# A change to a kernel

A Trainium2 kernel in Tile for eight cores. Each change is traced through the code before it is run; then its result is given, and at the end why.

## The inputs

From the reference program:

~~~python
D_MODEL = 1024
BATCH = 1
SEQ = 512
DEPTH = 2
CTX_LEN = 256
GRID_W = 64
HEAD_DIM = 64
FOURIER_W = 256
FOURIER_GROUPS = 4
ATTN_HEADS = 6
ATTN_KV_HEADS = 2
ATTN_GROUP = ATTN_HEADS // ATTN_KV_HEADS
ATTN_W = ATTN_HEADS * HEAD_DIM
KV_W = ATTN_KV_HEADS * HEAD_DIM
RWKV_HEADS = 6
RWKV_W = RWKV_HEADS * HEAD_DIM
MIX_W = FOURIER_W + ATTN_W + RWKV_W
WINDOW = 128
BLOCK = 128
ROPE_BASE = 10000.0
DECAY_LORA = 64
ICLR_LORA = 64
GATE_LORA = 128
CONV_W = 3
FFN_DIM = 2752
N_MOD = 9
NORM_EPS = 1e-6
GN_EPS = 64e-5
IN_WIDTHS = (FOURIER_W, ATTN_W, KV_W, KV_W, RWKV_W, RWKV_W, RWKV_W, DECAY_LORA, DECAY_LORA, ICLR_LORA, ICLR_LORA, GATE_LORA)
IN_W = FOURIER_W + ATTN_W + 2 * KV_W + 3 * RWKV_W + 2 * DECAY_LORA + 2 * ICLR_LORA + GATE_LORA
kernel_name = 'hybrid_fourier_swa_rwkv7_prefix_dit'
_drawn_inputs = setup_float32
def setup_float32(seed: int = 0) -> dict:
    key = jax.random.key(0)
    ks = jax.random.split(key, 32)
    L, D, F = DEPTH, D_MODEL, FFN_DIM
    f32 = jnp.float32
    def nrm(i, shape, scale):
        return jax.random.normal(ks[i], shape, f32) * scale
    return {
        'x': nrm(0, (BATCH, SEQ, D), 1.0),
        'c': nrm(1, (BATCH, D), 1.0),
        'ctx': nrm(2, (BATCH, CTX_LEN, D), 1.0),
        'c_ctx': nrm(3, (D,), 1.0),
        'mod_w': nrm(4, (L, D, N_MOD * D), 0.5 * D ** -0.5),
        'mod_b': nrm(5, (L, N_MOD * D), 0.02),
        'norm_g': 1.0 + nrm(6, (L, 6, D), 0.05),
        'ffn1_wi': nrm(7, (L, D, 2 * F), D ** -0.5),
        'ffn1_wo': nrm(8, (L, F, D), F ** -0.5),
        'mix_w_in': nrm(9, (L, D, IN_W), D ** -0.5),
        'mix_w_out': nrm(10, (L, MIX_W, D), MIX_W ** -0.5),
        'attn_sink': nrm(11, (L, ATTN_HEADS), 0.5),
        'rwkv_conv': nrm(12, (L, CONV_W, 3 * RWKV_W), 0.2).at[:, CONV_W // 2].add(1.0),
        'rwkv_w0': jax.random.uniform(ks[13], (L, 2, RWKV_W), f32, -6.0, 1.0),
        'rwkv_w2': nrm(14, (L, 2, DECAY_LORA, RWKV_W), 0.1),
        'rwkv_a0': nrm(15, (L, 2, RWKV_W), 0.5),
        'rwkv_a2': nrm(16, (L, 2, ICLR_LORA, RWKV_W), 0.5 * ICLR_LORA ** -0.5),
        'rwkv_g2': nrm(17, (L, GATE_LORA, RWKV_W), GATE_LORA ** -0.5),
        'rwkv_k_k': 0.85 + nrm(18, (L, RWKV_W), 0.05),
        'rwkv_k_a': 1.0 + nrm(19, (L, RWKV_W), 0.05),
        'rwkv_r_k': nrm(20, (L, RWKV_HEADS, HEAD_DIM), 0.1),
        'rwkv_ln_g': 1.0 + nrm(21, (L, RWKV_W), 0.05),
        'rwkv_ln_b': nrm(22, (L, RWKV_W), 0.02),
        'ffn2_wi': nrm(23, (L, D, 2 * F), D ** -0.5),
        'ffn2_wo': nrm(24, (L, F, D), F ** -0.5),
    }
def setup_float32(seed=0):
    import zlib
    import numpy as np
    out = dict(_drawn_inputs(seed))
    spreads = {}
    factors = {'attn_sink': 64.0,
     'rwkv_w2': 4.426,
     'rwkv_k_k': 15.117,
     'rwkv_k_a': 3.852,
     'rwkv_ln_g': 13.609,
     'rwkv_ln_b': 33.991}
    for name, (base, spread) in spreads.items():
        noise = np.random.default_rng([zlib.crc32(name.encode()), seed]).standard_normal(out[name].shape)
        drawn = base * np.exp(spread * noise) if base else spread * noise
        out[name] = jnp.asarray(drawn.astype(out[name].dtype))
    for name, factor in factors.items():
        out[name] = (out[name] * factor).astype(out[name].dtype)
    return out
def setup_inputs():
    return {k: jnp.asarray(v).astype(jnp.bfloat16) for k, v in setup_float32(0).items()}
~~~

## The kernel

This version passes the check below. Parts that the changes do not touch are left out, as marked.

~~~python
import numpy as np
import ml_dtypes
import concourse.bass as bass
from concourse import mybir
from concourse.kernels.custom_comms import mesh
F32 = mybir.dt.float32
BF = mybir.dt.bfloat16
ALU = mybir.AluOpType
ACT = mybir.ActivationFunctionType
AX = mybir.AxisListType
G8 = [list(range(8))]
AXES = ("core_a", "core_b", "hbm")
# ... lines 13 to 31 left out
def _consts():
# ... lines 33 to 39 left out
    st = [same & lt, same & lt.T]
# ... lines 41 to 62 left out
    pm = np.zeros((128, 128), np.float32)
# ... lines 64 to 66 left out
    rope = np.zeros((8, 128, 2, 2, 96), np.float32)
    for r in range(8):
        ang = np.zeros((128, 96))
        for dd in range(128):
            f = dd % 32
            if f < 16:
                ang[dd, :64] = r * inv[f]
            else:
                ang[dd, :64] = np.arange(64) * inv[f - 16]
        sg = np.where(d % 64 < 32, -1.0, 1.0)[:, None]
        co, si = np.cos(ang), np.sin(ang) * sg
# ... lines 78 to 90 stand in the diff
        ql = np.arange(64) + 64 * r
        qc = np.arange(32) + 32 * r
        for R in range(8):
            kl = np.arange(64) + 64 * R
            kc = np.arange(32) + 32 * R
            th = 2 * np.pi * ((kl[:, None] * ql[None]) % 512) / 512
            df[r, :64, R, 0:64] = np.cos(th) / np.sqrt(512)
            df[r, :64, R, 96:160] = np.sin(th) / np.sqrt(512)
            th = 2 * np.pi * ((kc[:, None] * qc[None]) % 256) / 256
            df[r, 64:, R, 64:96] = np.cos(th) / np.sqrt(256)
            df[r, 64:, R, 160:192] = np.sin(th) / np.sqrt(256)
    c["dft"] = _bf(df.astype(np.float32))
    f = np.arange(64)
    th = 2 * np.pi * ((f[:, None] * f[None]) % 64) / 64
    cd = np.zeros((128, 2, 128))
# ... lines 106 to 108 left out
    c["cd"] = _bf(cd.astype(np.float32))
# ... lines 110 to 122 left out
class _Kern:
    def __init__(self, tc, ins, outs):
        self.tc, self.nc, self.ins, self.outs = tc, tc.nc, ins, outs
        self.flip = 0
    def ps(self, shape, dt=F32, tag="ps"):
        return self.psum.tile(shape, dt, name=tag, tag=tag, bufs={"ps": 5, "at": 2, "atp": 1}[tag])
    def after(self, dma, inst):
        if inst is not None:
            self.tc.add_manual_dep(dma.ins, inst.ins.name, mybir.DependencyInfo(mybir.DependencyClass.Sync, mybir.DependencyReason.DATA), reason="pace")
        return dma
    def load(self, out, in_):
        d = self.nc.sync.dma_start(out=out, in_=in_)
        self.after(d, self.gate)
        return d
    def feed(self, inst, n=1):
        self.gate = inst
# ... lines 139 to 145 left out
    def copy(self, out, in_):
        self.flip ^= 1
        if self.flip:
            self.nc.scalar.copy(out, in_)
        else:
            self.nc.vector.tensor_copy(out, in_)
    def acopy(self, out, in_):
        self.nc.scalar.copy(out, in_)
    def vcopy(self, out, in_):
        self.nc.vector.tensor_copy(out, in_)
    def tt(self, out, a, b, op, eng=None):
        (eng or self.nc.vector).tensor_tensor(out=out, in0=a, in1=b, op=op)
    def stt(self, out, a, s, b, op0, op1):
        self.nc.vector.scalar_tensor_tensor(out=out, in0=a, scalar=s, in1=b, op0=op0, op1=op1)
    def mm(self, out, lhsT, rhs, start=True, stop=True):
        return self.nc.tensor.matmul(out, lhsT, rhs, start=start, stop=stop)
# ... lines 162 to 164 left out
        nc.scalar.activation(tmp, x, ACT.Exp, scale=-1.0)
        nc.scalar.activation(tmp, tmp, ACT.Ln, bias=self.b_one[0:n])
        nc.scalar.activation(out, tmp, ACT.Exp, scale=-1.0)
    def run(self):
        tc, nc, ins = self.tc, self.nc, self.ins
        self.gate = None
# ... lines 171 to 173 left out
        with tc.sbuf_pool(name="cst", bufs=1) as cst, tc.sbuf_pool(name="wts", bufs=2) as wts, \
# ... lines 175 to 178 left out
            with tc.sbuf_pool(name="ffnA", bufs=1, reuse_waits="tile") as p:
                self.rounds([self.ffn_in(0, 0, c, p) for c in range(3)])
                rest = self.ffn(0, 0, p, [], lambda c: self.chain(self.ffn_post(0, 0, c), self.mix_in(0, c)))
                self.drain(rest)
            self.mixer(0)
            with tc.sbuf_pool(name="ffnB", bufs=1, reuse_waits="tile") as p:
# ... lines 185 to 187 left out
                self.drain(rest)
            self.mixer(1)
            with tc.sbuf_pool(name="ffnC", bufs=1, reuse_waits="tile") as p:
                self.rounds([self.chain(self.mix_post(1, c), self.ffn_in(1, 1, c, p)) for c in range(2)])
                rest = self.ffn(1, 1, p, [], lambda c: self.chain(self.ffn_post(1, 1, c), self.final(c, p)))
                self.drain(rest)
# ... lines 194 to 198 left out
    def step(g):
        if g is not None:
            next(g, None)
    @staticmethod
    def drain(gens):
        for g in gens:
            for _ in g:
                pass
# ... lines 207 to 218 left out
    def setup(self):
        tc, nc, ins, cst = self.tc, self.nc, self.ins, self.cst
# ... lines 221 to 224 left out
        C = {}
        mpc = tc.sbuf_pool(name="modp", bufs=1)
        mp = mpc.__enter__()
# ... lines 228 to 249 left out
        self.C = C
        ld("ident")
        self.ident = C["ident"]
# ... lines 253 to 258 left out
        self.b_eps, self.b_gn, self.b_one = bia[:, 0:1], bia[:, 1:2], bia[:, 2:3]
# ... lines 260 to 266 left out
        self.RhT = cst.tile([128, 12, 96], BF, name="RhT")
        nc.gpsimd.memset(self.RhT[:], 0.0)
        self.xs = [cst.tile([128, 8, 32], F32, name="x%d" % c) for c in range(3)]
        pt = self.ps([128, 8, 96], BF)
        for k in range(8):
            nc.tensor.transpose(pt[:, k, :], xt[:, k * 128:(k + 1) * 128], self.ident[0:96, 0:96])
        for c in range(3):
            self.copy(self.xs[c][:], pt[:, :, 32 * c:32 * c + 32])
        pr = self.ps([128, 2, 128], BF)
        for i in range(2):
            nc.tensor.transpose(pr[:, i, :], rows[:, i, :], self.ident[:])
        rT = cst.tile([128, 2, 128], F32, name="rT")
        nc.vector.tensor_copy(rT[:], pr[:])
        self.gT = rT[:, 0, 0:96].rearrange("p (l g k) -> p l g k", l=2, g=6)
        self.mbT = rT[:, 1, 16:34].rearrange("p (l t) -> p l t", l=2)
        self.convT = rT[:, 1, 34:88].rearrange("p (l m) -> p l m", l=2)
        cT = rT[:, 1, 0:16]
        th = cst.tile([128, 16], F32, name="cth")
        self.sigmoid(th[:], cT, th[:])
        scT = self.scT = cst.tile([128, 8, 2], BF, name="scT")
        self.tt(scT[:].rearrange("p k c -> p c k"), th[:].rearrange("p (c k) -> p c k", c=2), cT.rearrange("p (c k) -> p c k", c=2), ALU.mult)
        self.modA = cst.tile([128, L, 3, 8, 2], F32, name="modA")
        self.modB = cst.tile([128, L, 3, 8, 2], F32, name="modB")
# ... lines 290 to 297 stand in the diff
        nc.gpsimd.memset(self.lw2[:], 0.0)
        self.la2 = cst.tile([128, 2, 384], BF, name="la2")
        nc.gpsimd.memset(self.la2[:], 0.0)
# ... lines 301 to 307 stand in the diff
        mpc.__exit__(None, None, None)
        self.ld, self.arrs = ld, arrs
    def mods(self, l, mw, stream):
# ... lines 311 to 318 stand in the diff
        self.msend = nc.vector.tensor_tensor(out=msend[:].rearrange("p (t c) -> p t c", c=2), in0=pm[:],
                                             in1=self.mbT[:, l, :].unsqueeze(2).to_broadcast([128, 9, 2]), op=ALU.add)
        mall = mp.tile([128, 8, 18], F32, name="mall")
        self.gather(mall[:], msend[:], stream)
        mv = mall[:].rearrange("p r f -> p (r f)").rearrange("p (i k c) -> p i k c", i=9, k=8)
        for j in range(3):
            gp = self.gT[:, l, 2 * j, :].unsqueeze(2).to_broadcast([128, 8, 2])
            gq = self.gT[:, l, 2 * j + 1, :].unsqueeze(2).to_broadcast([128, 8, 2])
            self.stt(self.modA[:, l, j], mv[:, 3 * j + 1], 1.0, gp, ALU.add, ALU.mult)
            nc.vector.tensor_copy(self.modB[:, l, j], mv[:, 3 * j])
            self.stt(self.modC[:, l, j], mv[:, 3 * j + 2], 0.5 if j != 1 else 1.0, gq, ALU.mult, ALU.mult)
    def rstd_of(self, c, pieces):
        nc, pool = self.nc, self.nrm
        sq = pool.tile([128, 8, 32], BF, name="nsq%d" % c, tag="nsq%d" % c)
        for k0, h in pieces:
            nc.scalar.activation(sq[:, k0:k0 + h.shape[1], :], h, ACT.Square)
        yield
# ... lines 336 to 352 left out
    def postnorm(self, l, j, c, pieces):
        x = self.xs[c]
        oc = self.nrm.tile([128, 8, 32], F32, name="noc%d" % c, tag="nxa%d" % c)
# ... lines 356 to 367 left out
    def load_ffn(self, l, which):
        nc, ins, pid = self.nc, self.ins, self.pid
        nm = "ffn1" if which == 0 else "ffn2"
# ... lines 371 to 389 left out
    def ffn(self, l, which, p, pend, make_tail):
        tc, nc, ins = self.tc, self.nc, self.ins
# ... lines 392 to 411 left out
        def W(c, d2s):
            for d2 in d2s:
                if d2 == 0:
                    send[c] = p.tile([128, 8, 8, 32], BF, name="send%d" % c)
                po = self.ps([128, 2, 8, 32], tag="at")
# ... lines 417 to 426 left out
        st = self.step
# ... lines 428 to 435 left out
        with tc.manual_schedule(engines={mybir.EngineType.PE}):
            if pend:
# ... lines 438 to 440 left out
                self.drain(pend)
# ... lines 442 to 445 left out
            if n == 3:
# ... lines 447 to 450 left out
                self.drain(t[0:1])
            else:
                st(t[0]); W(1, (0, 1)); st(t[0]); W(1, (2, 3)); st(t[0])
                self.drain(t[0:1])
        return t[1:]
    def ffn_post(self, l, which, c):
        po = self.ps([128, 8, 32])
# ... lines 458 to 461 left out
    def load_mix(self, l):
        src = self.ins["mix_w_in"][l].rearrange("(k p) f -> p k f", p=128)
        def w(k):
            if k == 0:
                self.w_in = self.wmix.tile([128, 8, IN_W], BF, name="w_in", offset=0)
            self.load(self.w_in[:, k], src[:, k])
        return [lambda k=k: w(k) for k in range(8)] + [lambda: self.load_mix_small(l)]
    def load_mix_small(self, l):
        nc, ins = self.nc, self.ins
        for z in range(2):
            self.load(self.lw2[64 * z:64 * z + 64, z, :], ins["rwkv_w2"][l, z])
            self.load(self.la2[64 * z:64 * z + 64, z, :], ins["rwkv_a2"][l, z])
        self.load(self.lb[0:1, 0, :], ins["rwkv_w0"][l:l + 1].rearrange("o z c -> o (z c)"))
        self.load(self.lb[0:1, 1, :], ins["rwkv_a0"][l:l + 1].rearrange("o z c -> o (z c)"))
        g2 = self.wmix.tile([128, 384], BF, name="g2", offset=55296)
        self.load(g2[:], ins["rwkv_g2"][l])
        pr = self.wmix.tile([96, 5, 384], BF, name="prow", offset=56064)
        for i, k in enumerate(("rwkv_k_k", "rwkv_k_a", "rwkv_r_k", "rwkv_ln_g", "rwkv_ln_b")):
            a = ins[k][l:l + 1]
# ... lines 481 to 490 stand in the diff
                                           in1=self.convT[:, l, :].unsqueeze(2).to_broadcast([128, 27, 128]), op=ALU.mult), self.gate)
        self.diag = diag
    def load_wout(self, l):
        wo = self.wmix.tile([128, 8, D], BF, name="w_out", offset=38912)
        src = self.ins["mix_w_out"][l].rearrange("(k p) f -> p k f", p=128)
        for kk in range(2):
            self.load(wo[:, 4 * kk:4 * kk + 4], src[:, 4 * kk:4 * kk + 4])
        self.w_out = wo
    def mixer(self, l):
        tc, nc, C = self.tc, self.nc, self.C
        ident = self.ident
        w = self.w_in
        with tc.sbuf_pool(name="mix%d" % l, bufs=1) as p:
            h = self.hm
            def proj(ps_ap, cols):
                for k in range(8):
                    self.mm(ps_ap, cols(k), h[:, k, 0:96], k == 0, k == 7)
# ... lines 508 to 510 left out
            ball = p.tile([128, 8, 32], BF, name="ball")
# ... lines 512 to 548 left out
            self.mm(pp[:].rearrange("p t q -> p (t q)"), C["perm"][:], qs[:].rearrange("p t q -> p (t q)"))
            qr = p.tile([128, 4, 96], F32, name="qr")
            t2 = p.tile([128, 4, 96], F32, name="qr2")
            rope = C["rope"]
            nc.gpsimd.tensor_tensor(out=qr[:, 0:3], in0=qs[:, 0:3], in1=rope[:, 0, 0:1, :].to_broadcast([128, 3, 96]), op=ALU.mult)
            nc.gpsimd.tensor_tensor(out=qr[:, 3:4], in0=qs[:, 3:4], in1=rope[:, 0, 1:2, :], op=ALU.mult)
            self.tt(t2[:, 0:3], pp[:, 0:3], rope[:, 1, 0:1, :].to_broadcast([128, 3, 96]), ALU.mult)
            self.tt(t2[:, 3:4], pp[:, 3:4], rope[:, 1, 1:2, :], ALU.mult)
            kT = p.tile([128, 96], BF, name="kTs")
            self.tt(kT[:], qr[:, 3], t2[:, 3], ALU.add)
            kall = p.tile([128, 8, 96], BF, name="kall")
            fvall = p.tile([96, 8, 384], BF, name="fvall")
            with tc.collective(replica_groups=G8, shared_outs=[kall[:], fvall[:]], sems=2, stream="kv") as cc:
                s2, s3 = cc.sems
                i2 = cc.remote_dma_broadcast_einops(kall[:], kT[:], remote_sem=s2, repeat="R p f -> S p R f")
                i3 = cc.remote_dma_broadcast_einops(fvall[:], fvs[:], remote_sem=s3, repeat="R p f -> S p R f")
# ... lines 565 to 592 stand in the diff
        pz = self.ps([128, 2, 192], tag="at")
        for ft in range(2):
            for R in range(8):
                self.mm(pz[:, ft, :], fvall[:, R, ft * 128:(ft + 1) * 128], C["dft"][:, R, :], R == 0, R == 7)
        cz = p.tile([128, 2, 192], BF, name="cz")
        nc.scalar.copy(cz[:], pz[:])
        py = self.ps([128, 2, 96], tag="at")
        for ft in range(2):
# ... lines 601 to 660 stand in the diff
        pl = self.ps([128, 3, 96])
        for i, o in enumerate((O_LW, O_LA, O_G)):
            proj(pl[:, i, :], lambda k, o=o: w[:, k, o:o + 128])
        lw_in = p.tile([128, 96], BF, name="lw_in")
        nc.scalar.activation(lw_in[:], pl[:, 0, :], ACT.Tanh)
        la_in = p.tile([128, 96], BF, name="la_in")
        nc.scalar.copy(la_in[:], pl[:, 1, :])
        tg = p.tile([128, 96], F32, name="lg_t")
        nc.scalar.activation(tg[:], pl[:, 2, :], ACT.Tanh, scale=0.5)
        lg_in = p.tile([128, 96], BF, name="lg_in")
        nc.vector.tensor_scalar(out=lg_in[:], in0=tg[:], scalar1=0.5, scalar2=0.5, op0=ALU.mult, op1=ALU.add)
        self.lo = (lw_in, la_in, lg_in)
    def lora_mid(self, p):
        nc = self.nc
        lw_in, la_in, lg_in = self.lo
# ... lines 676 to 688 left out
        cst = -0.5 * float(np.exp(-0.5))
# ... lines 690 to 692 left out
        gate = p.tile([96, 384], BF, name="gate")
        nc.scalar.copy(gate[:], pg[:])
        self.lo = (lw, at_, gate)
    def rwkv_decay(self, p, l):
        nc, C = self.nc, self.C
        pr = self.prow
        lw, at_, gate = self.lo
# ... lines 700 to 723 left out
        Dg = p.tile([128, 12, 64], F32, name="Dg")
# ... lines 725 to 742 left out
        self.dec = (Pin, Pex, naP, Pinv, naE, Pend, gate, Dg)
    def rwkv_conv(self, p, zp):
        tc, nc, C = self.tc, self.nc, self.C
        ident = self.ident
        id96 = ident[0:96, 0:96]
        pr = self.prow
        Pin, Pex, naP, mP, naE, mE, gate, Dg = self.dec
        diag = self.diag
        rkv = p.tile([96, 3, 384], BF, name="rkv")
        for q in (1, 0, 2):
            pc = self.ps([96, 384])
            for t3 in range(3):
                t = q * 3 + t3
                for j in range(3):
                    self.gate = self.mm(pc[0:64, t3 * 128:(t3 + 1) * 128], zp[:, t, j:j + 64], diag[:, j * 9 + t, :], j == 0, j == 2)
                for j in range(3):
# ... lines 759 to 764 stand in the diff
        id96 = ident[0:96, 0:96]
# ... lines 766 to 772 stand in the diff
        nc.scalar.activation(sq[:], kkr[:], ACT.Square)
        ss = p.tile([96, 6], F32, name="kkss")
        nc.vector.tensor_reduce(out=ss[:], in_=sq[:].rearrange("p (h d) -> p h d", h=6), axis=AX.X, op=ALU.add)
        nc.vector.tensor_scalar(out=ss[:], in0=ss[:], scalar1=1e-24, scalar2=None, op0=ALU.max)
        rn = p.tile([96, 6], F32, name="kkrn")
        nc.gpsimd.tensor_tensor(out=rn[:], in0=ss[:], in1=self.nhalf[0:96, 0:1].to_broadcast([96, 6]), op=ALU.pow)
        def v2(t):
            return t.rearrange("p (z c) -> p z c", z=2)
        def bz(t):
            return t.unsqueeze(1).to_broadcast([96, 2, 384])
        at = p.tile([96, 768], BF, name="at")
        rt = p.tile([96, 768], BF, name="rt")
        bt = p.tile([96, 768], BF, name="bt")
        kt = p.tile([96, 768], BF, name="kt")
        self.tt(v2(kt[:]), bz(k), v2(mP[:]), ALU.mult)
        self.tt(v2(rt[:]), bz(r), v2(Pin[:]), ALU.mult)
        kkn = p.tile([96, 384], BF, name="kkn")
        self.stt(kkn[:].rearrange("p (h d) -> p h d", h=6), kkr[:].rearrange("p (h d) -> p h d", h=6), -1.0,
                 rn[:].unsqueeze(2).to_broadcast([96, 6, 64]), ALU.mult, ALU.mult)
# ... lines 792 to 796 left out
        for src, dst in ((kt, kTt), (rt, 1), (at, 0), (bt, bT)):
            pt = self.ps([128, 6, 96], BF)
# ... lines 799 to 808 left out
        bend = p.tile([96, 768], BF, name="bend", tag="b")
        kend = p.tile([96, 768], BF, name="kend", tag="kd")
        self.tt(v2(bend[:]), bz(kkn[:]), v2(naE[:]), ALU.mult)
        self.tt(v2(kend[:]), bz(k), v2(mE[:]), ALU.mult)
        S = self.wmix.tile([96, 12, 4, 96], BF, name="S", offset=0)
        mk = C["mask"]
        for qi, lt in ((0, bT), (1, kTt)):
            for j in range(6):
                z = j // 3
                pc = self.ps([96, 2, 2, 96])
                self.mm(pc[:].rearrange("p e q t -> p e (q t)"), lt[:, j, :], arT[:, :, j, :])
                self.tt(S[:, 2 * j:2 * j + 2, 2 * qi, :], pc[:, :, 0, :], mk[:, z:z + 1, 0:96].to_broadcast([96, 2, 96]), ALU.mult)
                nc.scalar.copy(S[:, 2 * j:2 * j + 2, 2 * qi + 1, :], pc[:, :, 1, :])
        lev = C["lev"]
        def xt(nm, o):
            return self.wmix.tile([96, 12, 96], BF, name=nm, tag=nm, offset=o, bufs=2)
        def levmul(out, i, eng):
            for z in range(2):
                us = slice(6 * z, 6 * z + 6)
                r = eng.tensor_tensor(out=out[:, us, :], in0=S[:, us, 0, :], in1=lev[:, i, z:z + 1, :].to_broadcast([96, 6, 96]), op=ALU.mult)
            return r
        XT = xt("XT", 18432)
        levmul(XT, 0, nc.vector)
        self.tt(XT[:], XT[:], id96.unsqueeze(1).to_broadcast([96, 12, 96]), ALU.add)
        LTs = []
        for i in range(1, 6):
# ... lines 835 to 840 stand in the diff
            for u in range(6):
                nc.tensor.transpose(pt[:, u, :], XT[:, 6 * g + u, :], id96)
            self.copy(X[:, 6 * g:6 * g + 6, :], pt[:])
        LV = p.tile([96, 12, 64], BF, name="LV", tag="Pin")
        for i in range(1, 6):
            last = i == 5
            Gp = xt("Gp", 13824)
            XTn = xt("XT", 18432)
            Xn = None if last else xt("X", 23040)
            for g in range(3):
                us = slice(4 * g, 4 * g + 4)
                pc = self.ps([96, 4, 96])
                for u in range(4):
                    self.mm(pc[:, u, :], LTs[i - 1][:, 4 * g + u, :], X[:, 4 * g + u, :])
                self.tt(Gp[:, us, :], pc[:], id96.unsqueeze(1).to_broadcast([96, 4, 96]), ALU.add)
            for g in range(3):
                us = slice(4 * g, 4 * g + 4)
                if not last:
                    pa = self.ps([96, 4, 96])
                    for u in range(4):
                        self.mm(pa[:, u, :], XT[:, 4 * g + u, :], Gp[:, 4 * g + u, :])
                    self.acopy(Xn[:, us, :], pa[:])
                pb = self.ps([96, 4, 96])
                for u in range(4):
                    self.mm(pb[:, u, :], Gp[:, 4 * g + u, :], XT[:, 4 * g + u, :])
                if g == 1:
                    self.vcopy(XTn[:, us, :], pb[:])
                else:
                    self.acopy(XTn[:, us, :], pb[:])
            X, XT = Xn, XTn
            if i == 2:
                for g in range(2):
                    pc = self.ps([96, 6, 64])
# ... lines 874 to 879 stand in the diff
            for uu in range(4):
                u = 4 * g + uu
                self.mm(pc[:, uu, 0, :], XT[:, u, :], at[:, u * 64:u * 64 + 64])
                self.mm(pc[:, uu, 1, :], XT[:, u, :], LV[:, u, :])
            self.copy(WU[:, 4 * g:4 * g + 4], pc[:])
        mbs = self.mbs
        pcs = [self.ps([128, 3, 2, 64]) for _ in range(4)]
        for o, rs in ((slice(0, 64), slice(0, 64)), (slice(64, 128), slice(64, 96))):
            for zg in range(4):
                for hh in range(3):
                    hd = 3 * (zg % 2) + hh
                    u = 6 * (zg // 2) + hd
                    us = slice(u * 64, u * 64 + 64)
                    self.mm(pcs[zg][o, hh, 0, :], WU[rs, u, 0, :], bend[rs, us])
                    self.mm(pcs[zg][o, hh, 1, :], bend[rs, us], WU[rs, u, 1, :], True, False)
                    self.mm(pcs[zg][o, hh, 1, :], kend[rs, us], v[rs, hd * 64:hd * 64 + 64], False, True)
        for zg in range(4):
            z, g = zg // 2, zg % 2
            self.tt(mbs[:, 3 * g:3 * g + 3, z, 0:64], pcs[zg][:, :, 0, :], Dg[:, 6 * z + 3 * g:6 * z + 3 * g + 3, :], ALU.add)
# ... lines 899 to 915 stand in the diff
        for g in range(3):
            pc = self.ps([128, 4, 96])
            for uu in range(4):
                u = 4 * g + uu
                us = slice(u * 64, u * 64 + 64)
                for o, ts in ((slice(0, 64), slice(0, 64)), (slice(64, 128), slice(64, 96))):
                    self.mm(pc[o, uu, ts], WU[:, u, 0, :], S[:, u, 1, ts], True, False)
                    self.mm(pc[o, uu, ts], rt[:, us], ident[0:96, ts], False, True)
            nc.scalar.copy(RhT[0:64, 4 * g:4 * g + 4, 0:64], pc[0:64, :, 0:64])
            nc.scalar.copy(RhT[64:128, 4 * g:4 * g + 4, 64:96], pc[64:128, :, 64:96])
        ya = self.ya = self.ps([96, 384])
        for hd in range(6):
            hs = slice(hd * 64, hd * 64 + 64)
            for z in range(2):
                u = 6 * z + hd
                nc.tensor.matmul(ya[:, hs], S[:, u, 1, :], WU[:, u, 1, :], start=hd == 0 and z == 0, stop=False, skip_group_check=True)
                nc.tensor.matmul(ya[:, hs], S[:, u, 3, :], v[:, hs], start=False, stop=False, skip_group_check=True)
# ... lines 933 to 937 left out
        for i in range(15):
            ctx = i < 8
            ii = i % 8
            src = slice(64, 128) if ctx else slice(0, 64)
            dst = slice(64, 128) if i < 7 else slice(0, 64)
            for z in range(2):
                R = ii if z == 0 else 7 - ii
                Rn = (i + 1) % 8 if z == 0 else 7 - (i + 1) % 8
                pc = self.ps([128, 64])
                self.mm(pc[dst, :], ident[src, src], mv[src, R, z, 64:128], True, False)
                m = self.mm(pc[dst, :], mv[src, R, z, 0:64], Zs[src, R, z, :], False, True)
                nc.vector.tensor_copy(Zs[dst, Rn, z, :], pc[dst, :])
                if i == 0 and z == 0:
                    self.gate = m
            self.step(att)
        Zr = self.Zr = self.wmix.tile([128, 8, 128], BF, name="Zr", offset=36864)
        self.a2a(Zr[:], Zs[:].rearrange("p r z f -> p r (z f)"), "mb")
        self.drain([att])
    def bonus(self, p):
        nc = self.nc
        pr = self.prow
# ... lines 959 to 1007 stand in the diff
        nc.scalar.copy(mixT[:, 5:8, :], pt[:])
    def final(self, c, p):
        nc = self.nc
        xb = p.tile([128, 8, 32], BF, name="xb%d" % c)
        nc.vector.tensor_copy(xb[:], self.xs[c][:])
        pt = self.ps([32, 8, 128], BF)
        for k in range(8):
            nc.tensor.transpose(pt[:, k, :], xb[:, k, :], self.ident[:])
        xo = p.tile([32, 1024], BF, name="xo%d" % c)
        nc.scalar.copy(xo[:], pt[:].rearrange("p k f -> p (k f)"))
# ... lines 1018 to 1020 left out
        yield
~~~

## The check

Each version is built for the chip and then run in the instruction-level simulator with its race detector on. The run must end, and the outputs must be finite and agree with the reference within bounds. A version can fail by a data race, a semaphore race, a deadlock, NaN or inf, wrong values, a read of memory that it has not written, or a refusal by the build. The simulator fills memory that was never written with NaN and refuses most reads of bytes that still belong to an earlier tile. Tile gives a tile its slot at its first write; tiles of one tag take their slots in the order in which the code first writes them, while other ready work may be reordered; a deadlock over slots is found when the kernel is built.

## Change 1, to the kernel above

~~~diff
--- before.py
+++ after.py
@@ -78,13 +78,13 @@
         rope[r, :, 0, 0], rope[r, :, 0, 1] = co * 0.125, co
         rope[r, :, 1, 0], rope[r, :, 1, 1] = si * 0.125, si
     c["rope"] = rope
-    am = np.zeros((8, 96, 8, 96), np.float32)
+    am = np.zeros((8, 128, 8, 96), np.float32)
     for r in range(8):
         q = np.arange(64) + 64 * r
         for R in range(8):
             k = np.arange(64) + 64 * R
             am[r, :64, R, :64] = np.where(np.abs(q[:, None] - k[None]) <= 128, 0.0, -1e30)
-            am[r, 64:, R, :64] = -1e30
+        am[r, 64:] = am[r, :64]
     c["amask"] = _bf(am)
     df = np.zeros((8, 96, 8, 192), np.float64)
     for r in range(8):
@@ -290,8 +290,10 @@
         self.modC = cst.tile([128, L, 3, 8, 2], F32, name="modC")
         self.arT = cst.tile([128, 2, 6, 192], BF, name="arT")
         nc.gpsimd.memset(self.arT[:], 0.0)
-        self.qz = cst.tile([128, 2, 3, 96], BF, name="qz")
-        nc.gpsimd.memset(self.qz[:], 0.0)
+        self.qzl = cst.tile([128, 3, 2, 64], BF, name="qzl")
+        nc.gpsimd.memset(self.qzl[:], 0.0)
+        self.qzc = cst.tile([128, 2, 3, 32], BF, name="qzc")
+        nc.gpsimd.memset(self.qzc[:], 0.0)
         self.mbs = cst.tile([128, 8, 2, 128], BF, name="mbs")
         nc.gpsimd.memset(self.mbs[:], 0.0)
         self.lw2 = cst.tile([128, 2, 384], BF, name="lw2")
@@ -301,7 +303,7 @@
         self.lb = cst.tile([128, 2, 768], BF, name="lb")
         nc.gpsimd.memset(self.lb[:], 0.0)
         self.lq += self.load_ffn(0, 0)
-        self.mods(0, mp.tile([128, 8, 1152], BF, name="mw0"), "mods0")
+        self.drain([self.mods(0, mp.tile([128, 8, 1152], BF, name="mw0"), "mods0")])
         self.feed(None, 2)
         self.feed(self.msend, 3)
         self.gate = None
@@ -311,8 +313,11 @@
         nc, ins, mp = self.nc, self.ins, self.nrm
         for kk in range(4):
             self.load(mw[:, kk * 2:kk * 2 + 2, :], ins["mod_w"][l].rearrange("(k p) f -> p k f", p=128)[:, kk * 2:kk * 2 + 2, :])
+        yield
         pm = self.ps([128, 9, 2])
         for k in range(8):
+            if k == 4:
+                yield
             for t in range(9):
                 nc.tensor.matmul(pm[:, t, :], mw[:, k, t * 128:(t + 1) * 128], self.scT[:, k, :], start=k == 0 and t == 0, stop=k == 7, skip_group_check=True)
         msend = mp.tile([128, 18], F32, name="msend")
@@ -481,10 +486,14 @@
             if k == "rwkv_r_k":
                 a = a.rearrange("o h d -> o (h d)")
             self.load(pr[:, i, :], a.to_broadcast([96, 384]))
-        sk = self.wmix.tile([96, 6], BF, name="sink", offset=59904)
-        self.load(sk[:], ins["attn_sink"][l:l + 1].to_broadcast([96, 6]))
-        skf = self.wmix.tile([96, 6], F32, name="sinkf", offset=59936)
-        nc.vector.tensor_copy(skf[:], sk[:])
+        sk = self.wmix.tile([128, 6], BF, name="sink", offset=59904)
+        self.load(sk[:], ins["attn_sink"][l:l + 1].to_broadcast([128, 6]))
+        skf = self.wmix.tile([128, 5], F32, name="sinkf", offset=59936)
+        nc.gpsimd.memset(skf[96:128, 3:5], 0.0)
+        for e in range(2):
+            nc.gpsimd.tensor_copy(skf[64 * e:64 * e + 64, 0:3], sk[64 * e:64 * e + 64, e::2])
+        for t in range(3):
+            nc.gpsimd.tensor_copy(skf[32 * t:32 * t + 32, 3:5], sk[32 * t:32 * t + 32, t::3])
         self.g2, self.prow, self.sink = g2, pr, skf
         diag = self.wmix.tile([128, 27, 128], BF, name="diag", offset=38912)
         self.after(nc.gpsimd.tensor_tensor(out=diag[:], in0=self.ident[:].unsqueeze(1).to_broadcast([128, 27, 128]),
@@ -565,28 +574,38 @@
                 cc.wait_inc(s2, i2, acquire=[kall[:]])
                 cc.wait_inc(s3, i3, acquire=[fvall[:]])
             lo, hi = slice(0, 64), slice(64, 128)
-            self.tt(self.qz[lo, 0, 0:3:2], qr[lo, 0:2], t2[lo, 0:2], ALU.add)
-            self.tt(self.qz[lo, 0, 1], qr[hi, 0], t2[hi, 0], ALU.add)
-            self.tt(self.qz[hi, 1, 0:3:2], qr[hi, 1:3], t2[hi, 1:3], ALU.add)
-            self.tt(self.qz[hi, 1, 1], qr[lo, 2], t2[lo, 2], ALU.add)
+            ql, qc = self.qzl, self.qzc
+            for dl, dc, a, ts in ((ql[lo, 0:2, 0], qc[lo, 0, 0:3:2], lo, slice(0, 2)), (ql[lo, 0:1, 1], qc[lo, 0, 1:2], hi, slice(0, 1)),
+                                  (ql[hi, 1:3, 1], qc[hi, 1, 0:3:2], hi, slice(1, 3)), (ql[hi, 2:3, 0], qc[hi, 1, 1:2], lo, slice(2, 3))):
+                self.tt(dl, qr[a, ts, 0:64], t2[a, ts, 0:64], ALU.add)
+                if l == 0:
+                    self.tt(dc, qr[a, ts, 64:96], t2[a, ts, 64:96], ALU.add, nc.gpsimd)
             mixT = p.tile([128, 8, 96], BF, name="mixT")
             self.rwkv_a(p, l)
             self.fourier(p, fvall, mixT)
             with tc.manual_schedule(engines={mybir.EngineType.PE, mybir.EngineType.DVE, mybir.EngineType.Activation}):
-                self.rwkv_b(p, l, self.attention(p, kall, fvall, mixT))
-            self.bonus(p)
-            self.halves = [self.ps([128, 4, 96], tag="at") for i in range(2)]
-            self.out_proj(mixT, range(0, 5))
-            if l == 0:
-                self.mods(1, self.wmix.tile([128, 8, 1152], BF, name="mw1", offset=9216), "mods1")
-            self.rwkv_c(p, l, mixT)
-            self.out_proj(mixT, range(5, 8))
-    def out_proj(self, mixT, fts):
-        for i in range(2):
+                self.rwkv_wu(p)
+                self.rwkv_b(p, l, self.attention(p, l, kall, fvall, mixT))
+                self.halves = [self.ps([128, 4, 96], tag="at") for i in range(2)]
+                n = 96 if l == 0 else 64
+                self.out_proj(mixT, range(0, 5), (0,), n)
+                if l == 0:
+                    mods = self.mods(1, self.wmix.tile([128, 8, 1152], BF, name="mw1", offset=9216), "mods1")
+                    self.step(mods)
+                self.rwkv_ya()
+                self.out_proj(mixT, range(0, 5), (1,), n)
+                if l == 0:
+                    self.step(mods)
+                self.rwkv_c(p, l, mixT)
+                self.out_proj(mixT, range(5, 8), (0, 1), n)
+                if l == 0:
+                    self.drain([mods])
+    def out_proj(self, mixT, fts, halves, n):
+        for i in halves:
             for d4 in range(4):
                 dt = 4 * i + d4
                 for ft in fts:
-                    self.nc.tensor.matmul(self.halves[i][:, d4, :], self.w_out[:, ft, dt * 128:(dt + 1) * 128], mixT[:, ft, :],
+                    self.nc.tensor.matmul(self.halves[i][:, d4, 0:n], self.w_out[:, ft, dt * 128:(dt + 1) * 128], mixT[:, ft, 0:n],
                                           start=ft == 0 and d4 == 0, stop=ft == 7, skip_group_check=True)
     def fourier(self, p, fvall, mixT):
         nc, C = self.nc, self.C
@@ -601,60 +620,101 @@
             self.mm(py[:, ft, :], C["cd"][:, 0, :], cz[:, ft, 0:96], True, False)
             self.mm(py[:, ft, :], C["cd"][:, 1, :], cz[:, ft, 96:192], False, True)
         nc.scalar.copy(mixT[:, 0:2, :], py[:])
-    def attention(self, p, kall, fvall, mixT):
+    def attention(self, p, l, kall, fvall, mixT):
         nc, C = self.nc, self.C
-        id96 = self.ident[0:96, 0:96]
-        sm = p.tile([96, 6], F32, name="asm")
-        den = p.tile([96, 6], F32, name="aden")
-        po = self.ps([96, 6, 64], tag="atp")
+        ident = self.ident
+        po = self.ps([128, 512], tag="atp")
+        pol = po[:, 0:384].rearrange("p (j f) -> p j f", j=3)
+        poc = po[0:96, 384:512].rearrange("p (g f) -> p g f", g=2)
         am = C["amask"]
-        es = p.tile([96, 6], F32, name="aes")
-        ss, ee, mm_, eTs = {}, {}, {}, {}
-        def S(hh):
-            kv, t = hh // 3, hh % 3
-            s = ss[hh] = p.tile([96, 768], F32, name="asc", tag="t%d" % (1 + hh % 2))
-            mx = mm_[hh] = p.tile([96, 3], F32, name="amx", bufs=2)
+        nm = p.tile([128, 5], F32, name="anm")
+        sm = p.tile([128, 5], F32, name="asm")
+        es = p.tile([128, 5], F32, name="aes")
+        ee, eTs = {}, {}
+        for t in (nm, sm):
+            nc.gpsimd.memset(t[96:128, 3:5], 1.0)
+        def S(j):
+            s = p.tile([128, 768], F32, name="asc", tag="t%d" % (1 + j % 2))
+            mx = p.tile([128, 2], F32, name="amx", bufs=2)
             for i in range(2):
-                ps = self.ps([96, 384], tag="at")
-                self.mm(ps[:], self.qz[:, kv, t, :], kall[:, 4 * i:4 * i + 4, :].rearrange("p r t -> p (r t)"))
+                ps = self.ps([128, 384], tag="at")
+                self.mm(ps[:], self.qzl[:, j].rearrange("p e t -> p (e t)"), kall[:, 4 * i:4 * i + 4, :].rearrange("p r t -> p (r t)"))
                 nc.vector.tensor_tensor_reduce(out=s[:, i * 384:(i + 1) * 384], in0=ps[:], in1=am[:, 4 * i:4 * i + 4, :].rearrange("p r t -> p (r t)"),
-                                               scale=1.0, scalar=self.sink[:, hh:hh + 1] if i == 0 else mx[:, 0:1], op0=ALU.add, op1=ALU.max,
+                                               scale=1.0, scalar=self.sink[:, j:j + 1] if i == 0 else mx[:, 0:1], op0=ALU.add, op1=ALU.max,
                                                accum_out=mx[:, i:i + 1])
                 if i == 0:
                     yield
-            nc.vector.tensor_scalar(out=mx[:, 2:3], in0=mx[:, 1:2], scalar1=-1.0, scalar2=None, op0=ALU.mult)
-            e = ee[hh] = p.tile([96, 768], BF, name="aE", bufs=2)
-            nc.scalar.activation(e[:], s[:], ACT.Exp, bias=mx[:, 2:3], accum_out=sm[:, hh:hh + 1])
-            nc.scalar.activation(es[:, hh:hh + 1], self.sink[:, hh:hh + 1], ACT.Exp, bias=mx[:, 2:3])
+            nc.vector.tensor_scalar(out=nm[:, j:j + 1], in0=mx[:, 1:2], scalar1=-1.0, scalar2=None, op0=ALU.mult)
+            e = ee[j] = p.tile([128, 768], BF, name="aE", bufs=2)
+            nc.scalar.activation(e[:], s[:], ACT.Exp, bias=nm[:, j:j + 1], accum_out=sm[:, j:j + 1])
             yield
-        def T(hh):
+        def T(j):
+            pe = self.ps([96, 8, 128], BF)
+            for R in range(8):
+                nc.tensor.transpose(pe[:, R, :], ee[j][:, R * 96:(R + 1) * 96], ident[:])
+            eTs[j] = p.tile([96, 8, 128], BF, name="aET", bufs=2)
+            nc.scalar.copy(eTs[j][:], pe[:])
+            yield
+        def V(j):
+            a, b = ((0, 64), (0, 128), (64, 128))[j]
+            for R in range(8):
+                self.mm(pol[:, j, a:b], eTs[j][:, R, :], fvall[:, R, 256 + a:256 + b], R == 0, R == 7)
+            yield
+        def CS(g):
+            ps = self.ps([96, 256], tag="at")
+            self.mm(ps[:].rearrange("p (r t) -> p r t", r=8), self.qzc[:, g].rearrange("p e t -> p (e t)"), kall[:, :, 64:96])
+            mx = p.tile([96, 2], F32, name="acx", bufs=2)
+            nc.vector.tensor_reduce(out=mx[:, 0:1], in_=ps[:], axis=AX.X, op=ALU.max)
+            nc.vector.tensor_scalar(out=nm[0:96, 3 + g:4 + g], in0=mx[:, 0:1], scalar1=self.sink[0:96, 3 + g:4 + g], scalar2=-1.0, op0=ALU.max, op1=ALU.mult)
+            e = ee[3 + g] = p.tile([96, 256], BF, name="acE", tag=("ball", "halo0")[g])
+            nc.scalar.activation(e[:], ps[:], ACT.Exp, bias=nm[0:96, 3 + g:4 + g], accum_out=sm[0:96, 3 + g:4 + g])
+            yield
+        def CT(g):
             pe = self.ps([96, 8, 96], BF)
             for R in range(8):
-                nc.tensor.transpose(pe[:, R, :], ee[hh][:, R * 96:(R + 1) * 96], id96)
-            eTs[hh] = p.tile([96, 8, 96], BF, name="aET", bufs=2)
-            nc.scalar.copy(eTs[hh][:], pe[:])
+                nc.tensor.transpose(pe[64:96, R, :], ee[3 + g][:, R * 32:(R + 1) * 32], ident[0:96, 0:96])
+            eTs[3 + g] = p.tile([96, 8, 96], BF, name="acT", tag=("bt", "kt")[g])
+            nc.scalar.copy(eTs[3 + g][64:96], pe[64:96])
             yield
-        def V(hh):
-            kv = hh // 3
+        def CV(g):
             for R in range(8):
-                self.mm(po[:, hh, :], eTs[hh][:, R, :], fvall[:, R, 256 + 64 * kv:256 + 64 * kv + 64], R == 0, R == 7)
+                self.mm(poc[:, g, :], eTs[3 + g][64:96, R, :], fvall[64:96, R, 256 + 64 * g:320 + 64 * g], R == 0, R == 7)
             yield
-        yield from S(0)
-        yield from S(1)
-        for hh in range(6):
-            yield from T(hh)
-            if hh + 2 < 6:
-                yield from S(hh + 2)
-            yield from V(hh)
-        self.tt(den[:], sm[:], es[:], ALU.add)
-        rd = p.tile([96, 6], F32, name="ard")
-        nc.vector.reciprocal(rd[:], den[:])
-        o = p.tile([96, 384], BF, name="ao")
-        self.tt(o[:].rearrange("p (h d) -> p h d", h=6), po[:], rd[:].unsqueeze(2).to_broadcast([96, 6, 64]), ALU.mult)
-        pt = self.ps([128, 3, 96], BF, tag="at")
-        for t in range(3):
-            nc.tensor.transpose(pt[:, t, :], o[:, t * 128:(t + 1) * 128], id96)
-        nc.scalar.copy(mixT[:, 2:5, :], pt[:])
+        n = 5 if l == 0 else 3
+        order = [S(0), S(1), T(0), S(2), V(0), T(1), CS(0), V(1), T(2), CS(1), V(2), CT(0), CT(1), CV(0), CV(1)]
+        if l == 1:
+            order = [S(0), S(1), T(0), S(2), V(0), T(1), V(1), T(2), V(2)]
+        for g in order:
+            yield from g
+        self.tt(es[:, 0:n], self.sink[:, 0:n], nm[:, 0:n], ALU.add)
+        nc.scalar.activation(es[:, 0:n], es[:, 0:n], ACT.Exp)
+        self.tt(es[:, 0:n], es[:, 0:n], sm[:, 0:n], ALU.add)
+        rd = p.tile([128, 5], F32, name="ard")
+        nc.vector.reciprocal(rd[:, 0:n], es[:, 0:n])
+        yield
+        o = p.tile([128, 3, 64], BF, name="ao")
+        for a, j, hs, fs in ((0, 0, slice(0, 2), slice(0, 64)), (0, 2, slice(2, 3), slice(64, 128)),
+                             (64, 0, slice(0, 1), slice(0, 64)), (64, 1, slice(1, 3), slice(64, 128))):
+            k = hs.stop - hs.start
+            self.tt(o[a:a + 64, hs, :], pol[a:a + 64, hs, fs], rd[a:a + 64, hs].unsqueeze(2).to_broadcast([64, k, 64]), ALU.mult)
+        if l == 0:
+            oc = p.tile([96, 2, 64], BF, name="aoc")
+            self.tt(oc[:], poc, rd[0:96, 3:5].unsqueeze(2).to_broadcast([96, 2, 64]), ALU.mult)
+        yield
+        pt = self.ps([128, 3, 96], BF)
+        for e in range(2):
+            es_ = slice(64 * e, 64 * e + 64)
+            for j in range(3):
+                nc.tensor.transpose(pt[es_, j, 0:64], o[es_, j, :], ident[es_, es_])
+        nc.scalar.copy(mixT[:, 2:5, 0:64], pt[:, :, 0:64])
+        if l == 0:
+            pt2 = self.ps([128, 2, 3, 32], BF)
+            for e in range(2):
+                for g in range(2):
+                    nc.tensor.transpose(pt2[64 * e:64 * e + 64, g].rearrange("p t c -> p (t c)"), oc[:, g, :], ident[0:96, 0:96])
+            for e in range(2):
+                es_ = slice(64 * e, 64 * e + 64)
+                self.vcopy(mixT[es_, 2:5, 64:96], pt2[es_].rearrange("p g t c -> p (g t) c")[:, e::2])
     def lora_in(self, p, proj):
         nc = self.nc
         w = self.w_in
@@ -759,6 +819,12 @@
                     self.mm(pc[64:96, t3 * 128:(t3 + 1) * 128], zp[:, t, 66 + j:66 + j + 32], diag[:, j * 9 + t, :], j == 0, j == 2)
             nc.scalar.copy(rkv[:, q, :], pc[:])
         self.rkv = rkv
+        v = rkv[:, 2, :].rearrange("p (h d) -> p h d", h=6)
+        vm = p.tile([96, 6], F32, name="vm")
+        nc.vector.tensor_reduce(out=vm[:], in_=v, axis=AX.X, op=ALU.add)
+        nc.vector.tensor_scalar(out=vm[:], in0=vm[:], scalar1=1.0 / 64, scalar2=None, op0=ALU.mult)
+        vc = self.vc = p.tile([96, 384], BF, name="vc")
+        self.tt(vc[:].rearrange("p (h d) -> p h d", h=6), v, vm[:].unsqueeze(2).to_broadcast([96, 6, 64]), ALU.subtract, nc.gpsimd)
     def rwkv_a(self, p, l):
         tc, nc, C = self.tc, self.nc, self.C
         ident = self.ident
@@ -766,7 +832,7 @@
         pr = self.prow
         Pin, Pex, naP, mP, naE, mE, gate, Dg = self.dec
         rkv = self.rkv
-        r, k, v = rkv[:, 0, :], rkv[:, 1, :], rkv[:, 2, :]
+        r, k, v = rkv[:, 0, :], rkv[:, 1, :], self.vc
         kkr = p.tile([96, 384], F32, name="kkr")
         self.tt(kkr[:], k, pr[:, 0, :], ALU.mult)
         sq = p.tile([96, 384], F32, name="kksq")
@@ -835,6 +901,10 @@
             LT = p.tile([96, 12, 96], BF, name="LT%d" % i) if i in (3, 4) else xt("LT", 9216)
             LTs.append(LT)
             self.last_lt = levmul(LT, i, nc.vector if i == 1 else nc.gpsimd)
+        for q in (1, 3):
+            for z in range(2):
+                us = slice(6 * z, 6 * z + 6)
+                self.last_q = self.after(nc.gpsimd.tensor_tensor(out=S[:, us, q, :], in0=S[:, us, q, :], in1=mk[:, z:z + 1, 96:192].to_broadcast([96, 6, 96]), op=ALU.mult), self.last_lt)
         X = xt("X", 23040)
         for g in range(2):
             pt = self.ps([96, 6, 96], BF)
@@ -874,6 +944,13 @@
                     for u in range(6):
                         self.mm(pc[:, u, :], S[:, 6 * g + u, 2, :], v[:, u * 64:u * 64 + 64])
                     self.copy(LV[:, 6 * g:6 * g + 6, :], pc[:])
+        self.ra = (S, XT, at, LV, bend, kend, rt)
+        self.bonus(p)
+    def rwkv_wu(self, p):
+        nc = self.nc
+        S, XT, at, LV, bend, kend, rt = self.ra
+        v = self.vc
+        Dg = self.dec[7]
         WU = self.wmix.tile([96, 12, 2, 64], BF, name="WU", offset=27648)
         for g in range(3):
             pc = self.ps([96, 4, 2, 64])
@@ -899,17 +976,12 @@
             nc.scalar.copy(mbs[:, 3 * g:3 * g + 3, z, 64:128], pcs[zg][:, :, 1, :])
         mbr = self.wmix.tile([128, 8, 256], BF, name="mbr", offset=30720)
         self.a2a(mbr[:], mbs[:].rearrange("p s z f -> p s (z f)"), "mb")
-        self.rw = (S, WU, rt, rkv, mbr)
+        self.rw = (S, WU, rt, mbr)
     def rwkv_b(self, p, l, att):
         tc, nc, C = self.tc, self.nc, self.C
         ident = self.ident
-        S, WU, rt, rkv, mbr = self.rw
-        v = rkv[:, 2, :]
-        mk = C["mask"]
-        for q in (1, 3):
-            for z in range(2):
-                us = slice(6 * z, 6 * z + 6)
-                self.after(nc.gpsimd.tensor_tensor(out=S[:, us, q, :], in0=S[:, us, q, :], in1=mk[:, z:z + 1, 96:192].to_broadcast([96, 6, 96]), op=ALU.mult), self.last_lt)
+        S, WU, rt, mbr = self.rw
+        v = self.vc
         for _ in range(4):
             self.step(att)
         RhT = self.RhT
@@ -959,49 +1031,41 @@
         gate = self.dec[6]
         rkv = self.rkv
         r, k, v = rkv[:, 0, :], rkv[:, 1, :], rkv[:, 2, :]
+        eng = nc.gpsimd
         rk = p.tile([96, 384], F32, name="rk", tag="kkr")
-        self.tt(rk[:], r, k, ALU.mult)
-        self.tt(rk[:], rk[:], pr[:, 2, :], ALU.mult)
+        self.after(eng.tensor_tensor(out=rk[:], in0=r, in1=k, op=ALU.mult), self.last_q)
+        self.tt(rk[:], rk[:], pr[:, 2, :], ALU.mult, eng)
         rs = p.tile([96, 6], F32, name="rks")
         nc.vector.tensor_reduce(out=rs[:], in_=rk[:].rearrange("p (h d) -> p h d", h=6), axis=AX.X, op=ALU.add)
+        lg = p.tile([96, 384], F32, name="lgg", tag="qr2")
+        self.tt(lg[:], pr[:, 3, :], gate[:], ALU.mult, eng)
         bg = p.tile([96, 384], F32, name="bg", tag="qr")
-        self.tt(bg[:].rearrange("p (h d) -> p h d", h=6), v.rearrange("p (h d) -> p h d", h=6), rs[:].unsqueeze(2).to_broadcast([96, 6, 64]), ALU.mult)
-        self.tt(bg[:], bg[:], pr[:, 4, :], ALU.add)
-        self.tt(bg[:], bg[:], gate[:], ALU.mult)
-        lg = p.tile([96, 384], F32, name="lgg", tag="qr2")
-        self.tt(lg[:], pr[:, 3, :], gate[:], ALU.mult)
+        self.tt(bg[:].rearrange("p (h d) -> p h d", h=6), v.rearrange("p (h d) -> p h d", h=6), rs[:].unsqueeze(2).to_broadcast([96, 6, 64]), ALU.mult, eng)
+        self.tt(bg[:], bg[:], pr[:, 4, :], ALU.add, eng)
+        self.tt(bg[:], bg[:], gate[:], ALU.mult, eng)
         self.ro = (lg, bg)
-    def rwkv_c(self, p, l, mixT):
-        nc = self.nc
-        lg, bg = self.ro
-        ya, Zr = self.ya, self.Zr
-        id96 = self.ident[0:96, 0:96]
+    def rwkv_ya(self):
         for hd in range(6):
             hs = slice(hd * 64, hd * 64 + 64)
             for z in range(2):
                 u = 6 * z + hd
-                nc.tensor.matmul(ya[:, hs], self.RhT[:, u, :], Zr[:, hd, z * 64:z * 64 + 64], start=False, stop=z == 1, skip_group_check=True)
-        yv = ya[:].rearrange("p (h d) -> p h d", h=6)
-        def hb(t):
-            return t.unsqueeze(2).to_broadcast([96, 6, 64])
+                self.nc.tensor.matmul(self.ya[:, hs], self.RhT[:, u, :], self.Zr[:, hd, z * 64:z * 64 + 64], start=False, stop=z == 1, skip_group_check=True)
+    def rwkv_c(self, p, l, mixT):
+        nc = self.nc
+        lg, bg = self.ro
+        ya = self.ya
+        id96 = self.ident[0:96, 0:96]
         y2 = p.tile([96, 6, 64], F32, name="y2", tag="t1")
-        nc.scalar.activation(y2[:], yv, ACT.Square)
-        st = p.tile([96, 4, 6], F32, name="yst")
-        nc.vector.tensor_reduce(out=st[:, 0], in_=yv, axis=AX.X, op=ALU.add)
-        nc.vector.tensor_scalar(out=st[:, 1], in0=st[:, 0], scalar1=1.0 / 64, scalar2=None, op0=ALU.mult)
-        nc.vector.tensor_reduce(out=st[:, 2], in_=y2[:], axis=AX.X, op=ALU.add)
-        self.tt(st[:, 3], st[:, 1], st[:, 1], ALU.mult)
-        self.stt(st[:, 2], st[:, 2], 1.0 / 64, st[:, 3], ALU.mult, ALU.subtract)
-        nc.vector.tensor_scalar(out=st[:, 2], in0=st[:, 2], scalar1=0.0, scalar2=None, op0=ALU.max)
-        nc.scalar.activation(st[:, 2], st[:, 2], ACT.Ln, bias=self.b_gn[0:96])
-        nc.scalar.activation(st[:, 3], st[:, 2], ACT.Exp, scale=-0.5)
+        nc.scalar.activation(y2[:].rearrange("p h d -> p (h d)"), ya[:], ACT.Square)
         y = p.tile([96, 6, 64], F32, name="y", tag="kksq")
-        yf = y[:].rearrange("p h d -> p (h d)")
-        self.tt(y[:], yv, hb(st[:, 1]), ALU.subtract)
-        self.tt(yf, yf, lg[:], ALU.mult)
-        self.tt(y[:], y[:], hb(st[:, 3]), ALU.mult)
+        self.tt(y[:].rearrange("p h d -> p (h d)"), ya[:], lg[:], ALU.mult)
+        st = p.tile([96, 3, 6], F32, name="yst")
+        nc.vector.tensor_reduce(out=st[:, 0], in_=y2[:], axis=AX.X, op=ALU.add)
+        nc.scalar.activation(st[:, 1], st[:, 0], ACT.Ln, bias=self.b_gn[0:96], scale=1.0 / 64)
+        nc.scalar.activation(st[:, 2], st[:, 1], ACT.Exp, scale=-0.5)
+        self.tt(y[:], y[:], st[:, 2].unsqueeze(2).to_broadcast([96, 6, 64]), ALU.mult)
         o = p.tile([96, 384], BF, name="yo")
-        self.tt(o[:], yf, bg[:], ALU.add)
+        self.tt(o[:], y[:].rearrange("p h d -> p (h d)"), bg[:], ALU.add)
         pt = self.ps([128, 3, 96], BF)
         for t in range(3):
             nc.tensor.transpose(pt[:, t, :], o[:, t * 128:(t + 1) * 128], id96)
~~~

### Trace

1. Hunks in order.
- `amask` grows from 96 to 128 rows.
- `qz` becomes `qzl` [128,3,2,64] and `qzc` [128,2,3,32].
- `mods` becomes a generator, drained in setup.
- The sink tile becomes [128,5], filled by GpSimd.
- The mixer rearranges its calls. `rwkv_wu` is split off, and `out_proj` takes halves and a width `n`.
- `attention` is rewritten: packed local heads, separate context part, PSUM tags `at`, `atp`, `ps`.
- `vc` (centred v) is added.
- The S masks and `bonus` move into `rwkv_a`.
- `rwkv_ya` is split off, and `rwkv_c` drops the mean.

2. Mask. `am[r, 64:] = am[r, :64]` sits after the R loop, so rows 64 to 127 repeat the 64 local queries. Columns 64:96 of each R remain 0, so context keys stay visible. The loader is left out; the per-partition bytes do not change.

3. Does the `qzl` layout name the right head? Tile t of `qr` holds head 2t low and 2t+1 high.
- `ql[lo,0:2,0]` takes low of t=0,1: heads 0,2 at j=0,1, e=0.
- `ql[lo,0:1,1]` takes high of t=0: head 1.
- `ql[hi,1:3,1]` takes heads 3,5 at j=1,2.
- `ql[hi,2:3,0]` takes low of t=2: head 4.

So (j,e) is head 2j+e, with heads 0-2 on the kv0 rows and 3-5 on the kv1 rows; the rest is the memset's zero. `qzc` gets t=0,2 then 1 per g, so (g,t) is head 3g+t. Widths are 64 and 32 on both sides. Each add's two SBUF inputs share a start quadrant.

4. GpSimd now adds `qr[hi,0]` into `qc[lo,0,1:2]`, so input and output start at different partitions. Both inputs are SBUF and nothing touches PSUM. The Trainium skill does not say that such a shift is refused; it only says ordinary work splits over cores by 16 partitions. This stays a small residual doubt.

5. Sink. `sk[64e.., e::2]` yields heads e, e+2, e+4 in columns 0:3, matching 2j+e. `sk[32t.., t::3]` yields heads t, t+3 in columns 3:5, matching 3g+t. Rows 96:128 of 3:5 are memset, so every byte is written. Offset 59936 plus 20 bytes follows 59904 plus 12.

6. Local scores. lhsT is [128,128], rhs [128,384], output 1536 bytes in one bank. The first reduce starts from the sink and the second from `mx[:,0:1]`, so `nm` is minus the maximum including the sink. j=0 uses `t1`, j=1 `t2`, j=2 `t1` again, written after S(0)'s Exp in code order.

7. Do the groups in `po` harm one another? V(0) writes columns 0:64, V(1) 128:256, V(2) 320:384, and CV 384:448 and 448:512, on one 2 KiB bank. Each issues its eight matmuls without a yield, and PE order is manual, so each group ends before the next start. The PSUM page says a start clears bits and leaves data, so finished sums survive. The o reads pick j=0,1 at 0:64 and j=2 at 64:128 for e=0, then j=0 at 0:64 and j=1,2 at 64:128 for e=1: exactly the written columns.

8. CV uses rows 64:96 while V uses rows 0:96, into one bank. Could row tiles collide? V starts at row 0 with 96 rows, so its row groups include CV's rows; it is not a disjoint tile running alongside. CT(0) and CT(1), also rows 0:96, stand between, and CV(0) awaits a ScalarE copy of the later transposes. CV(0) and CV(1) share a row tile. No conflict.

9. Context path. CS yields [96,256] from `kall[:, :, 64:96]`, context keys only, as the old -1e30 rows demanded. CT puts [32,96] at partitions 64:96, only those rows are copied, and CV reads only those, against `fvall[64:96]`. Tags: `acE` takes 512 bytes, as `ball`; `acT` takes 1536, as `bt` and `kt`, whose transposes come earlier. `halo0`'s size is left out.

10. Denominator. With n=5, rows 96:128 of columns 3:5 hold sink 0, `nm` 1 and `sm` 1, all finite. With n=3 only columns 0:3 are read. `es` becomes exp(sink-max)+sum.

11. Output transposes. `o[es_, j]` goes to `pt[es_, j, 0:64]`; e=0 and e=1 use different row tiles in the same bank but different quadrants (0-63, 64-127), which the PSUM page measures as clean. `pt2` rows flatten to head 3g+t, and `e::2` picks heads e, e+2, e+4. That matches feature 128j+64e.

12. Layer 1 leaves `mixT[:, 2:5, 64:96]` unwritten. Does anyone read it? `out_proj` uses `mixT[:, ft, 0:n]` with n=64, and the consumer runs `mix_post(1, c)` for c in range(2), that is, 64 tokens. The body of `mix_post` is left out.

13. Is centring v exact? LV, the `kend` term, and `S[:,u,3]` times v are all linear in v along the head dimension, and state columns 64:128 carry the same index. The mean over the 64 columns is thus zero apart from rounding, so variance is sum(y²)/64. Ln gets scale 1/64 and bias `b_gn`; Exp with -0.5 gives rstd. y·lg·rstd + bg equals the old product. `bonus` still uses uncentred `rkv[:, 2, :]`.

14. Names. `rwkv_wu` unpacks all seven of `self.ra`; `self.dec[7]` is Dg; `self.rw` has four on both sides. `last_q` is set before `bonus` runs. Tags `kkr`, `qr`, `qr2`: their former readers (kkn, the q adds) stand earlier in the code.

15. The moved S mask follows the ScalarE copies into q=1,3, and readers come in `rwkv_b`. Tile tracks both.

16. Slots and deadlock. In `rwkv_wu` four `pcs` need four of five `ps` slots; the WU copies come before, and `ya` is not yet written. Later `ya` holds one, `pm` one, and `rwkv_c`'s `pt` one. `halves` take both `at` slots after the attention is drained. `mw1` covers 9216 to 27648, over LT, Gp, XT and X; their last reader is in `rwkv_wu`, earlier on PE, so its load can proceed before PE reaches `pm`. `pm`'s two parts surround only matmuls in other banks, so its start flag is not disturbed.

17. Space. `qzl` plus `qzc` equal the old 1152 bytes; `aET` adds 1024, `vc` 768. Growth is small; the total cannot be formed.

18. Weighing: no fault was found. The riskiest new access is the partly written layer-1 `mixT`, closed by `mixT[:, ft, 0:n]`; the partition-shifted GpSimd add and the unseen loaders keep some doubt. The forecast is that it passes.

Verdict before the run: it passes the check (chance of passing: 80 in 100).

### Result

The version passed the check.

## Why change 1 passed

A near version read memory that it had not written, or went out of bounds:

~~~text
concourse.bass_interp.WorkerFailure: Worker process crashed during simulation: 1 (exit code 1), 2 (exit code 1), 3 (exit code 1), 4 (exit code 1), 5 (exit code 1), 6 (exit code 1), 7 (exit code 1), 8 (exit code 1)
Worker 1 raised RuntimeError: Attempt to read data for sbuf tensor sinkf_562 (id: 68) accessed memory that's partially uninitialized
(The other workers' errors are in this exception's `raised`, and on stderr.)
~~~

From that version to this one:

~~~diff
--- before.py
+++ after.py
@@ -490,4 +490,5 @@
         self.load(sk[:], ins["attn_sink"][l:l + 1].to_broadcast([128, 6]))
         skf = self.wmix.tile([128, 5], F32, name="sinkf", offset=59936)
+        nc.gpsimd.memset(skf[96:128, 3:5], 0.0)
         for e in range(2):
             nc.gpsimd.tensor_copy(skf[64 * e:64 * e + 64, 0:3], sk[64 * e:64 * e + 64, e::2])
@@ -706,11 +707,13 @@
             for j in range(3):
                 nc.tensor.transpose(pt[es_, j, 0:64], o[es_, j, :], ident[es_, es_])
+        nc.scalar.copy(mixT[:, 2:5, 0:64], pt[:, :, 0:64])
         if l == 0:
-            for hh in range(6):
-                g, t = hh // 3, hh % 3
-                ts = slice(32 * t, 32 * t + 32)
-                nc.tensor.transpose(pt[64 * (hh % 2):64 * (hh % 2) + 64, hh // 2, 64:96], oc[ts, g, :], ident[ts, ts])
-        q = 96 if l == 0 else 64
-        nc.scalar.copy(mixT[:, 2:5, 0:q], pt[:, :, 0:q])
+            pt2 = self.ps([128, 2, 3, 32], BF)
+            for e in range(2):
+                for g in range(2):
+                    nc.tensor.transpose(pt2[64 * e:64 * e + 64, g].rearrange("p t c -> p (t c)"), oc[:, g, :], ident[0:96, 0:96])
+            for e in range(2):
+                es_ = slice(64 * e, 64 * e + 64)
+                self.vcopy(mixT[es_, 2:5, 64:96], pt2[es_].rearrange("p g t c -> p (g t) c")[:, e::2])
     def lora_in(self, p, proj):
         nc = self.nc
~~~

The near version broke at the packed sink tile. `skf` is [128, 5], but the copies into columns 3:5 run only for t in range(3), at `skf[32 * t:32 * t + 32, 3:5]`, so they fill rows 0 to 95. The copies into 0:3 fill all 128 rows. With l == 0, n is 5, and `self.tt(es[:, 0:n], self.sink[:, 0:n], nm[:, 0:n], ALU.add)` reads all 128 rows of all five columns. Rows 96:128 of columns 3:5 therefore need a writer.

`nc.gpsimd.memset(skf[96:128, 3:5], 0.0)` is that writer. The near version lacks it, and its message names `sinkf` as "partially uninitialized". The message does not name the reading instruction. Of the printed reads of `self.sink` only this add reaches those bytes, since CS reads only `self.sink[0:96, 3 + g:4 + g]` and S reads only columns 0 to 2. The other operands of the chain are filled by the memset of 1.0 into `nm` and `sm` over the same rows.

The deciding rule is the check's: no read of memory that was never written. The near version also transposed `oc` from 32-row slices into one PSUM tile; its run stopped at the sink, so nothing is shown about that form.

On a chip. No chip run of this version is shown, and a pass in the simulator leaves that open.

The trace in hindsight. The forecast was right. Steps 5 and 10 decided it: "Rows 96:128 of 3:5 are memset, so every byte is written", and the finite values that reach the add with n=5.

Step 17's numbers hold: the two `aET` buffers each grow from 8*96*2 = 1536 to 8*128*2 = 2048 bytes, which is 1024 together, the `t1`/`t2` score tiles keep 3072 bytes, and `qzl` 768 plus `qzc` 384 is 1152.

Step 11 is false in one clause: "which the PSUM page measures as clean". The clean runs on different quadrants of one bank paired two different engines. For two TensorE writes from different row tiles that page gives no clean run; it quotes AWS that different row tiles cannot access one bank at the same time. The clause did not decide the result in the simulator.

The pass settles the doubt over the partition-shifted GpSimd add in step 4 for the checker only, and the unseen sizes and readers in steps 2, 9 and 12, which rested on left-out lines. Step 18 named `mixT` as riskiest; the sink tile was the nearer risk.

To carry over. When a tile is repacked so that column groups cover different row counts, check that every row of each column an instruction reads over the full height has a writer, including the rows whose results are discarded.
